# A change to a kernel

A Trainium2 kernel in raw Bass for eight cores. Each change is traced through the code before it is run; then its result is given, and at the end why.

## The inputs

From the reference program:

~~~python
D_MODEL = 2048
BATCH = 1
SEQ = 512
DEPTH = 1
D_A = D_MODEL // 2
D_B = D_MODEL // 2
A_HEADS = 8
A_EXPAND = D_A // A_HEADS
A_DV = D_A // A_HEADS
A_CHUNK = 64
B_HEADS = 16
B_KV_HEADS = 4
B_GROUP = B_HEADS // B_KV_HEADS
B_HEAD_DIM = D_B // B_HEADS
KV_DIM = B_KV_HEADS * B_HEAD_DIM
CMP_BLOCK = 32
CMP_STRIDE = 16
CMP_HIDDEN = 256
SLC_BLOCK = 64
SLC_TOP_N = 16
SLC_WEIGHTS = (1.0, 2.0, 2.0, 2.0, 1.0)
WINDOW = 512
Q_BLOCK = 128
ROPE_THETA = 500000.0
ROPE_DIM = B_HEAD_DIM // 4
D_FF = ((8 * D_MODEL // 3 + 255) // 256) * 256
EPS = 1e-6
NEG_INF = -1e30
FORCE_BONUS = 1e4
IN_SPLITS = (D_A, D_A, D_A, D_A, D_B, KV_DIM, KV_DIM, KV_DIM, KV_DIM, KV_DIM, KV_DIM, 3 * B_HEADS, D_MODEL, D_MODEL)
IN_COLS = 4 * D_A + D_B + 6 * KV_DIM + 3 * B_HEADS + 2 * D_MODEL
kernel_name = "hgrn2_nsa_parallel_hybrid_block"
_drawn_inputs = setup_inputs
def setup_inputs(seed: int = 0) -> dict:
    key = jax.random.key(seed)
    ks = jax.random.split(key, 32)
    L = DEPTH
    def nrm(k, shape, scale):
        return jax.random.normal(k, shape, jnp.float32) * scale
    def gain(k, shape):
        return 1.0 + 0.1 * jax.random.normal(k, shape, jnp.float32)
    flat = CMP_BLOCK * B_HEAD_DIM
    return {
        "x": nrm(ks[0], (BATCH, SEQ, D_MODEL), 1.0),
        "pre_mix_g": gain(ks[1], (L, D_MODEL)),
        "w_in": nrm(ks[2], (L, D_MODEL, IN_COLS), D_MODEL ** -0.5),
        "lb_table": nrm(ks[3], (L + 1, D_A), 0.5),
        "a_norm_g": gain(ks[4], (L, D_A)),
        "cmp_pe_k": nrm(ks[5], (L, CMP_BLOCK, B_HEAD_DIM), 0.1),
        "cmp_w1_k": nrm(ks[6], (L, flat, CMP_HIDDEN), flat ** -0.5),
        "cmp_b1_k": nrm(ks[7], (L, CMP_HIDDEN), 0.01),
        "cmp_w2_k": nrm(ks[8], (L, CMP_HIDDEN, B_HEAD_DIM), CMP_HIDDEN ** -0.5),
        "cmp_b2_k": nrm(ks[9], (L, B_HEAD_DIM), 0.01),
        "cmp_pe_v": nrm(ks[10], (L, CMP_BLOCK, B_HEAD_DIM), 0.1),
        "cmp_w1_v": nrm(ks[11], (L, flat, CMP_HIDDEN), flat ** -0.5),
        "cmp_b1_v": nrm(ks[12], (L, CMP_HIDDEN), 0.01),
        "cmp_w2_v": nrm(ks[13], (L, CMP_HIDDEN, B_HEAD_DIM), CMP_HIDDEN ** -0.5),
        "cmp_b2_v": nrm(ks[14], (L, B_HEAD_DIM), 0.01),
        "w_proj_a": nrm(ks[15], (L, D_A, D_MODEL), D_A ** -0.5),
        "w_proj_b": nrm(ks[16], (L, D_B, D_MODEL), D_B ** -0.5),
        "w_out": nrm(ks[17], (L, D_MODEL, D_MODEL), D_MODEL ** -0.5),
        "post_mix_g": gain(ks[18], (L, D_MODEL)),
        "pre_ffn_g": gain(ks[19], (L, D_MODEL)),
        "w_gate": nrm(ks[20], (L, D_MODEL, D_FF), D_MODEL ** -0.5),
        "w_up": nrm(ks[21], (L, D_MODEL, D_FF), D_MODEL ** -0.5),
        "w_down": nrm(ks[22], (L, D_FF, D_MODEL), D_FF ** -0.5),
        "post_ffn_g": gain(ks[23], (L, D_MODEL)),
    }
def setup_inputs(seed=0):
    import zlib
    import numpy as np
    out = dict(_drawn_inputs(seed))
    spreads = {}
    factors = {'cmp_pe_k': 8.0, 'cmp_b1_k': 64.0, 'cmp_b2_k': 200.0, 'cmp_b1_v': 8.0, 'cmp_b2_v': 8.0}
    for name, (base, spread) in spreads.items():
        noise = np.random.default_rng([zlib.crc32(name.encode()), seed]).standard_normal(out[name].shape)
        drawn = base * np.exp(spread * noise) if base else spread * noise
        out[name] = __import__('jax').numpy.asarray(drawn.astype(out[name].dtype))
    for name, factor in factors.items():
        out[name] = (out[name] * factor).astype(out[name].dtype)
    return out
~~~

## The kernel

This version passes the check below. Parts that the changes do not touch are left out, as marked.

~~~python
from contextlib import ExitStack
import numpy as np
import concourse.bass as bass
from concourse import mybir
F32 = mybir.dt.float32
F32R = mybir.dt.float32r
BF16 = mybir.dt.bfloat16
U32 = mybir.dt.uint32
ALU = mybir.AluOpType
ACT = mybir.ActivationFunctionType
AX = mybir.AxisListType
CORES = 8
P = 128
T = 512
OWN = T // CORES
PAST = T - OWN
D = 2048
DT = D // P
FF = 5632
FT = FF // P
FB = FF // 512
NT = T // P
HEADS = 8
KV = 4
DH = 64
PAIRS = 8
NC = 32
CB = 31
LEVELS = 7
EPS = 1e-6
NEG = -1e30
KB = 1024
UNIT = 1024
# ... lines 34 to 42 stand in the diff
    ("F1", ("sg0", "sg1"), (2, 2, 2, 2, 2, 2, 2, 2)),
    ("K", ("qb0", "qb1"), (2, 2, 2, 2, 2, 2, 2, 2)),
    ("V", ("ma0", "ma1", "ma2", "ma3", "mb0", "mb1", "mb2", "mb3"), (4, 4, 4, 4, 4, 4, 4, 4)),
    ("I0", (), (2, 2, 2, 2, 2, 2, 2, 2)),
    ("I1", (), (2, 2, 2, 2, 2, 2, 2, 2)),
)
ROUND_NAMES = [r[0] for r in ROUNDS]
FILLERS = ["pb0", "pb1", "pb2", "pb3"]
OWN_BANK = {b: 4 - (n + 1) % 2 for n, b in enumerate(FILLERS)}
OWN_BLOCKS = [b for r in ROUNDS for b in r[1] if b[:2] != "w1"] + FILLERS
LATE = ["pa0", "pa1", "pa2", "pa3"]
NEXT_X = ((2,), (3,), (4, 5), (6,), (7,))
FEATURE = ("C", "F0", "F1", "K")
def n_units(name):
    if name[:2] in ("w1", "pa", "pb"):
        return 4
    return FT // 2 if name[0] == "d" else 8
def weight_stream():
    stream, rest = [], []
    for name, own, between in ROUNDS:
        rest += [(b, q) for b in own for q in range(n_units(b))]
# ... lines 64 to 68 left out
    order = FILLERS + LATE + [f"o{j}" for j in range(4)]
    for j in range(FB):
        order += [f"g{j}", f"u{j}"]
    order += [f"d{j}" for j in range(4)]
    for b in order:
        stream += [(b, q) for q in range(n_units(b))]
# ... lines 75 to 82 stand in the diff
    places = {}
    for n, b in enumerate(OWN_BLOCKS):
        end = AT[b, n_units(b) - 1]
        after = [s for s in STREAM[end + 1:] if s[0] in ROUND_NAMES]
# ... lines 87 to 90 left out
        else:
            places[(OWN_BLOCKS + LATE)[n + 1], 2, 0] = b
# ... lines 93 to 95 left out
STEPS = 2 * PAIRS
# ... lines 97 to 99 left out
SPREAD_AT = [("o0", q, 0) for q in (4, 5, 6, 7)] + [("g3", q, 0) for q in (4, 5, 6, 7)]
LAST_SCORE, LAST_VALUE = ("I0", 7), ("I1", 1)
LAST_OWN_X = ("mb3", 7)
# ... lines 103 to 105 left out
def step_of(name, q, s):
    if name in ("I0", "I1"):
        return 16 * int(name[1]) + 2 * q + s
    return None
def hybrid_block(nc, w, x_t, x_own, w_gate, vecs, consts, mask, rope_k, pe, w2, b2, g_post, g_postf, out):
    with ExitStack() as ctx:
        def sem(name):
            return ctx.enter_context(nc.semaphore(name))
# ... lines 114 to 120 stand in the diff
        XH = at("x_hi", [P, DT, T], F32R, 48)
        XL = at("x_lo", [P, DT, T], F32R, 80)
        XO = at("own_x_parts", [P, DT, P], F32R, 112)
        small_at = [120 * KB]
        def small(name, shape, dt=F32):
# ... lines 126 to 128 left out
            assert small_at[0] <= int(Z_AT * KB)
# ... lines 130 to 132 left out
        cmaskb = small("cmp_mask_bf", [P, PAIRS, NC], BF16)
# ... lines 134 to 137 left out
        lbt = small("lb_tmp", [P, 3, HEADS])
        lb = small("lb", [P, HEADS])
        olb = small("one_minus_lb", [P, HEADS])
# ... lines 141 to 163 left out
        def z(name, shape, dt, kb):
            return at(name, shape, dt, Z_AT + kb)
# ... lines 166 to 175 left out
        SM = z("merge_gates", [P, 2, 4, 4, OWN], F32, 0)
# ... lines 177 to 182 left out
        KD = [z("cmp_in_k", [P, KV, T + 2], F32, 28), z("cmp_in_v", [P, KV, T + 2], F32, 36.25)]
# ... lines 184 to 192 left out
        LP = z("prefix", [P, HEADS, OWN], F32, 34)
        KF = z("k_own", [P, HEADS, OWN], F32, 36)
        LX = z("suffix", [P, HEADS, OWN], F32, 38)
# ... lines 196 to 199 left out
        EB = z("decay_all", [P, HEADS, OWN], F32, 42)
        KDT = z("k_rest_by_token", [P, HEADS, NT, P], F32, 12)
        ATT = z("att", [P, HEADS, OWN], F32, 72)
        IT = z("in_by_token", [P, 2, NT, T], F32, 28)
        ST = z("state", [P, HEADS, P], F32, 52)
# ... lines 205 to 211 stand in the diff
        QL = z("q_lo", [P, 2 * PAIRS, OWN], F32R, 68)
        KH = z("keys_hi", [P, T], F32R, 4)
        KS = [z("keys_hi_over_lo", [P, KV, T], F32R, 28), z("keys_lo_over_hi", [P, KV, T], F32R, 44)]
        Vb = z("values", [P, NT, 2, KV, DH], F32, 52)
        PB = [z(f"probs{i}", [P, T], F32, 36 + 2 * i) for i in range(3)]
        PT = [z("probs_t0", [P, NT, P], F32, 42), z("probs_t1", [P, NT, P], F32, 60)]
# ... lines 218 to 238 stand in the diff
        x_in = [sem(f"x_in{i}") for i in range(8)]
        landed = [sem(f"unit_landed{r}") for r in range(RAW_BASE)] + x_in
        wg_in, mask_in_s = sem("wg_in"), sem("mask_landed")
        landed += [wg_in, mask_in_s]
        landed += [sem(f"unit_landed{r}") for r in range(len(landed), RAW_BASE + RAW_MORE)]
        hi_ready, lo_ready, unit_done, bank_done = sem("hi_ready"), sem("lo_ready"), sem("unit_done"), sem("bank_done")
        vec_in, con_in, cmp_in, kcs_in = (sem(n) for n in ("vec_in", "con_in", "cmp_in", "kcs_in"))
        half_summed = sem("half_summed")
        const_ok, x_hi, x_lo, xo_ready, sq_done, ssum_ready, sums_done, std_ready, rstd_ready = (sem(n) for n in (
            "const_ok", "x_hi_ready", "x_lo_ready", "xo_ready", "sq_done", "ssum_ready", "sums_done", "std_ready", "rstd_ready"))
        rdiag_ready, rrow_done, rrow_ready = sem("rdiag_ready"), sem("rrow_done"), sem("rrow_ready")
        lb_shifted, lb_exp, lb_ready = sem("lb_shifted"), sem("lb_exp"), sem("lb_ready")
        parts_hi, parts_lo = sem("parts_hi_ready"), sem("parts_lo_ready")
        glog_done, glog_out, glog_dup, gates_ready = (sem(n) for n in ("glog_done", "glog_out", "glog_dup", "gates_ready"))
        pre_taken, own_taken, own_roped, turn_done, turn_taken = (sem(n) for n in (
            "pre_taken", "own_taken", "own_roped", "turn_done", "turn_taken"))
        hidden_out, hidden_turned = sem("hidden_out"), sem("hidden_turned")
        kd_ready, kd_in, blocks_ready, gelu_done, w2_done, cmp_biased, crot_done, kc_ready, vct_done, vc_ready = (
            sem(n) for n in ("kd_ready", "kd_in", "blocks_ready", "gelu_done", "w2_done",
                             "cmp_biased", "crot_done", "kc_ready", "vct_done", "vc_ready"))
        f_taken, sig_done, kd_done, kdt_done, kdt_ready = (sem(n) for n in (
            "f_taken", "sig_done", "kd_done", "kd_turned", "kdt_ready"))
        own_f, ln_done, px_ready, dec_done, qk_ready, lev_done, att_taken, eb_ready, qe_ready = (sem(n) for n in (
            "own_f_ready", "ln_done", "px_ready", "dec_done", "qk_ready", "lev_done", "att_taken", "eb_ready", "qe_ready"))
        krot_done, k_ready, ks_ready = sem("krot_done"), sem("k_ready"), sem("keys_parts_ready")
# ... lines 264 to 280 stand in the diff
        slot_of, before, use_of = [], [], []
# ... lines 282 to 288 stand in the diff
        for u in range(len(STREAM)):
# ... lines 290 to 297 stand in the diff
            before.append(last.get(r))
            uses[r] = uses.get(r, 1 if RAW_BASE <= r < RAW_BASE + 10 else 0) + 1
            use_of.append(uses[r])
            last[r] = u
        def wait_split(engine, u):
            engine.wait_ge(lo_ready, SPLIT_NO[u] + 1)
# ... lines 304 to 314 left out
        def tiles4(t):
            return t.rearrange("p (a b) -> p a b", a=4)
# ... lines 317 to 389 left out
        def _(pe_):
            def mm(o, l, r, start, stop):
                return nc.tensor.matmul(o, l, r, start=start, stop=stop, skip_group_check=True)
# ... lines 393 to 399 left out
            def turn(name):
                n = OWN_BLOCKS.index(name)
                turn_slot()
                src = ob[n % 2]
# ... lines 404 to 494 left out
            def side(name, q, s):
# ... lines 496 to 583 left out
                if here == ("pb1", 1, 0):
# ... lines 585 to 587 left out
                    for h in range(HEADS):
                        o = ps[:, 7, h * OWN:(h + 1) * OWN]
                        mm(o, ST[:, h, :], QA[:, h, :], True, False)
                        done = mm(o, IT[DH:P, h // 4, NT - 1, (h % 4) * P:(h % 4 + 1) * P], ATT[DH:P, h, :], False, True)
# ... lines 592 to 620 left out
                if here == ("g0", 0, 0):
                    sum_out(3)
                    pe_.wait_ge(late_out, 4)
                    keep_warm(1, 8)
                    for c in range(4):
                        pe_.wait_ge(h_ready, c + 1)
                        if c == 0:
                            pe_.wait_ge(late_taken, 4)
# ... lines 629 to 632 left out
                        o.then_inc(ht_done, 1)
            def turn_late(n):
                pe_.wait_ge(late_out, n + 1)
                if n == 1:
                    pe_.wait_ge(own_taken, len(OWN_BLOCKS))
                if n >= 2:
                    pe_.wait_ge(late_taken, n - 1)
                for c in range(4):
                    o = mm(ps[:, 2 + n % 2, c * OWN:(c + 1) * OWN], ob[n % 2][:, c * P:(c + 1) * P], sum_halves, True, True)
                o.then_inc(late_turned, 1)
            def spread_gain(n):
                if n < 4:
# ... lines 645 to 651 stand in the diff
                row, cols = (GP, GPF)[n // 4], slice(n % 4 * T, (n % 4 + 1) * T)
                mm(ps[0:OWN, n // 4 * 2 + n % 2, :], ones[0:1, 0:OWN], row[0:1, cols], True, True).then_inc(gain_spread, 1)
            def sum_out(j):
                pe_.wait_ge(o_out, j + 1)
                if j == 0:
                    pe_.wait_ge(oa_ready, 1)
                if j >= 2:
                    pe_.wait_ge(o_sq, j - 1)
                    pe_.wait_ge(o_gained, j - 1)
                mm(ps[0:OWN, 6 + j % 2, :], sum_halves, ob[j % 2][:], True, True).then_inc(o_summed, 1)
            def turn_gate(j):
                pe_.wait_ge(gate_out, j + 1)
                if j < 2:
                    pe_.wait_ge(o_sq, 4)
                    pe_.wait_ge(o_gained, 4)
                else:
                    pe_.wait_ge(hid_ready, j - 1)
                for c in range(4):
                    o = mm(ps[:, 6 + j % 2, c * OWN:(c + 1) * OWN], og[j % 2][:, c * P:(c + 1) * P], sum_halves, True, True)
                o.then_inc(gate_turned, 1)
            def turn_up(j):
                pe_.wait_ge(up_out, j + 1)
# ... lines 674 to 683 left out
            def all_tokens(u, name, q):
                hi_w, lo_w = whi[SPLIT_NO[u] % SPLIT_RING], low[slot_of[u]]
                rnd = ROUND_NAMES.index(name)
                if (name, q) == ("C", 0):
                    for part, (w, x) in enumerate(((hi_w, XH), (hi_w, XL), (lo_w, XH))):
# ... lines 689 to 695 left out
                        for k in range(2):
                            for c in range(4):
                                done = mm(ps[:, c, :], w[:, k * T + c * P:k * T + (c + 1) * P], x[:, k, :], part + k == 0, False)
                    done.then_inc(unit_done, 1)
                    return
                for j in range(2):
# ... lines 702 to 707 left out
                    for c in range(4):
# ... lines 709 to 711 left out
                        if name in FEATURE:
                            ws = slice(j * T + c * P, j * T + (c + 1) * P)
                            mm(o, hi_w[:, ws], XH[:, k, :], k == 0, False)
                            mm(o, hi_w[:, ws], XL[:, k, :], False, False)
                            done = mm(o, lo_w[:, ws], XH[:, k, :], False, k == DT - 1)
                        else:
                            ws, tok = slice(j * T, (j + 1) * T), slice(c * P, (c + 1) * P)
                            mm(o, XH[:, k, tok], hi_w[:, ws], k == 0, False)
                            mm(o, XH[:, k, tok], lo_w[:, ws], False, False)
                            done = mm(o, XL[:, k, tok], hi_w[:, ws], False, k == DT - 1)
                        if k == DT - 1 and c < 3:
                            done.then_inc(bank_done, 1)
# ... lines 724 to 743 stand in the diff
                wait_split(pe_, u)
                if q == 0:
                    pe_.wait_ge(parts_lo, PARTS.index("cmp0") + x + 1)
# ... lines 747 to 749 left out
                for jl in range(4):
                    j = 4 * q + jl
                    ws = slice(2 * P * jl, 2 * P * (jl + 1))
                    hi, lo = (t[x][:, j].rearrange("p a b -> p (a b)") for t in (RH, RL))
                    mm(o, hi, hi_w[:, ws], j == 0, False)
                    mm(o, hi, lo_w[:, ws], False, False)
                    done = mm(o, lo, hi_w[:, ws], False, j == 15)
                done.then_inc(unit_done, 1)
            pe_.wait_ge(const_ok, 1)
            keep_warm(7, 16)
            for u, (name, q) in enumerate(STREAM):
                if name in ROUND_NAMES:
                    all_tokens(u, name, q)
                elif name in OWN_BLOCKS:
                    n = OWN_BLOCKS.index(name)
                    if name == "qa0":
                        pe_.wait_ge(xo_ready, q + 1)
                    if q == 0:
                        if name in OWN_BANK:
                            pe_.wait_ge(pre_taken, 28)
# ... lines 770 to 788 stand in the diff
                        pe_.wait_ge(turn_taken, turns[0])
# ... lines 790 to 806 stand in the diff
                        elif j == 1:
                            pe_.wait_ge(o_out, 4)
                        else:
# ... lines 810 to 818 stand in the diff
                        if j == 0:
                            pe_.wait_ge(gate_out, FB)
                        elif j == 1:
                            pe_.wait_ge(up_out, FB)
# ... lines 823 to 833 stand in the diff
            act_fn = nc.scalar.activation
            def load_root():
                act_fn(root_warm[:], zero[:], ACT.Sqrt)
            def split_hi(n):
# ... lines 838 to 840 left out
                r = slot_of[u]
                if n >= SPLIT_RING:
                    act.wait_ge(unit_done, SPLIT_UNITS[n - SPLIT_RING] + 1)
                act.wait_ge(landed[r], 16 * use_of[u])
                act_fn(whi[n % SPLIT_RING][:], raw[r][:], ACT.Copy).then_inc(hi_ready, 1)
# ... lines 846 to 914 left out
            def take_hidden(x):
                act.wait_ge(unit_done, AT[("w1k", "w1v")[x], 3] + 1)
                if x:
                    act.wait_ge(hidden_turned, 1)
                act_fn(CH[:], ps[0:KV * CB, 6 + x, 0:2 * P], ACT.Copy).then_inc(hidden_out, 1)
# ... lines 920 to 932 left out
            def norm_square(src, n, j, done, summed):
                act.wait_ge(summed, j + 1)
                act_fn(junk[:], src, ACT.Square, accum_out=ssq[:, n, j:j + 1]).then_inc(done, 1)
                act.drain()
# ... lines 937 to 945 stand in the diff
                    for g in NEXT_X[q]:
                        round_x(g)
                if here == ("C", 5):
                    act.wait_ge(wg_in, 16)
                    act_fn(wgs[:, :, 0], wgf[:], ACT.Copy).then_inc(parts_hi, 1)
# ... lines 951 to 953 left out
                if here in (("pb1", 0), ("o2", 0), ("d0", 4)):
# ... lines 955 to 961 left out
                if here == ("C", 7):
                    act.wait_ge(rrow_done, 1)
                    act_fn(RSTD[:], ps[:, 6, :], ACT.Copy).then_inc(rrow_ready, 1)
# ... lines 965 to 1012 left out
                if here == ("V", 6):
                    turned()
                    prob_turn[-1] = turns[0]
                    act_fn(flat(PCT[:, 0:4, :]), ps[0:NC, 5, :], ACT.Copy)
                    act_fn(flat(PCT[:, 4:8, :]), ps[0:NC, 7, :], ACT.Copy).then_inc(turn_taken, 1)
# ... lines 1018 to 1030 left out
                    else:
                        round_keys(int(what[1]))
                if here == ("I1", 2):
# ... lines 1034 to 1041 stand in the diff
                    act_fn(flat(ST[:, 4 * half:4 * half + 4, :]), ps[:, 6 + half, :], ACT.Copy).then_inc(st_ready, 1)
                if here == ("pb1", 1):
                    act.wait_ge(ro_done, 1)
                    act_fn(OSQ[:], ps[:, 7, :], ACT.Square).then_inc(osq_ready, 1)
# ... lines 1046 to 1053 stand in the diff
                    act.wait_ge(turn_done, turn_no[OWN_BLOCKS[n - 2 if n < 2 else -1]])
# ... lines 1055 to 1064 stand in the diff
                    act.wait_ge(gain_spread, n + 1)
                    act_fn(row[:, cols], ps[0:OWN, n // 4 * 2 + n % 2, :], ACT.Copy).then_inc(gain_ready, 1)
                if name[0] == "o" and q == 2 and name != "o0":
                    j = int(name[1]) - 1
                    norm_square(ps[0:OWN, 6 + j % 2, :], 0, j, o_sq, o_summed)
                if name[0] == "o" and q == 7:
                    j = int(name[1])
                    act.wait_ge(unit_done, AT[name, 7] + 1)
                    if j < 2:
                        act.wait_ge(late_turned, 3 + j)
                    else:
                        act.wait_ge(o_summed, j - 1)
                    act_fn(ob[j % 2][:], ps[:, 4 + j % 2, :], ACT.Copy).then_inc(o_out, 1)
# ... lines 1078 to 1085 stand in the diff
                    act.drain()
                if here == ("g0", 6):
                    norm_root(1)
                    act.wait_ge(rh_half, 5)
                    act_fn(rh[DH:P, :], rn[0:OWN, 1:2], ACT.Copy)
                    act_fn(rh[0:DH, :], rn[0:OWN, 1:2], ACT.Copy).then_inc(rh_ready, 1)
                if name[0] == "g" and q == 7:
                    j = int(name[1:])
                    act.wait_ge(unit_done, AT[name, 7] + 1)
                    if j < 2:
                        act.wait_ge(o_summed, 3 + j)
                        act.wait_ge(rh_ready, 1)
                    else:
                        act.wait_ge(gate_turned, j - 1)
                    act_fn(og[j % 2][:], ps[:, 4 * (j % 2), :], ACT.Identity, scale=rh[:]).then_inc(gate_out, 1)
                if name[0] == "u" and q == 3:
                    j = int(name[1:])
                    act.wait_ge(gate_turned, j + 1)
# ... lines 1104 to 1113 stand in the diff
                if name[0] == "d" and q == FT // 2 - 1:
                    j = int(name[1])
                    act.wait_ge(unit_done, AT[name, q] + 1)
                    if j < 2:
                        act.wait_ge(gate_turned, FB - 1 + (1 - j))
                        act.wait_ge(gate_turned, FB)
                    else:
                        act.wait_ge(d_summed, j - 1)
                    act_fn(ob[j % 2][:], ps[:, j % 2, :], ACT.Copy).then_inc(d_out, 1)
# ... lines 1123 to 1131 left out
            for u, (name, q) in enumerate(STREAM):
                if not DIRECT[u]:
                    split_hi(SPLIT_NO[u] + LEAD)
# ... lines 1135 to 1138 left out
        def _(dve):
            tt, ts, stt = nc.vector.tensor_tensor, nc.vector.tensor_scalar, nc.vector.scalar_tensor_tensor
            MUL, ADD, SUB, MAX = ALU.mult, ALU.add, ALU.subtract, ALU.max
            def then():
                dve.drain()
# ... lines 1144 to 1153 left out
            def lo_part(dst, src, hi, ready, n, done):
                dve.wait_ge(ready, n)
                tt(dst, src, hi.bitcast(F32), SUB).then_inc(done, 1)
# ... lines 1157 to 1170 left out
            def blocks(x):
                dve.wait_ge(kd_in, 64)
                dve.wait_ge(cmp_in, 48)
                for kv in range(KV):
                    for jh in range(2):
                        src = KD[x][:, kv, 1 + 16 * jh:1 + 16 * jh + 16 * CB].rearrange("p (n s) -> p s n", s=16)[:, 0:16:2, :]
# ... lines 1177 to 1262 left out
            def side(name, q):
# ... lines 1264 to 1319 left out
                if here == ("F1", 0):
                    dve.wait_ge(crot_done, 1)
                    c, s = (con[0:DH, k:k + NC].unsqueeze(1).to_broadcast([DH, KV, NC]) for k in (K_CC, K_SC))
                    bank = ps[0:DH, 6, 384:T].rearrange("p (a b) -> p a b", a=KV)
# ... lines 1324 to 1371 left out
                if name == "V" and 1 <= q <= 4:
# ... lines 1373 to 1376 left out
                    bank = ps[:, 7, :]
# ... lines 1378 to 1387 left out
                if here == ("V", 5):
# ... lines 1389 to 1401 left out
                    tt(PC[:], PC[:], csum[:].unsqueeze(2).to_broadcast([P, PAIRS, NC]), MUL).then_inc(pc_ready, 1)
                for s in range(2):
                    k = step_of(name, q, s)
                    if k is not None:
# ... lines 1406 to 1409 left out
                        if 0 <= k - VALUE_LAG < STEPS and (k - VALUE_LAG) % 2:
                            hp = (k - VALUE_LAG) // 2
                            dve.wait_ge(v_done, 2 * hp + 2)
                            dve.tensor_copy(OBF[:, hp, :], ps[:, 7, 0:OWN]).then_inc(o_ready, 1)
                if here in SPLIT_AT:
                    what = SPLIT_AT[here]
                    if what == "q":
                        for half in range(2):
                            dve.wait_ge(cs_done, 1)
                            dve.wait_ge(parts_hi, PARTS.index("q") + 1)
                            v = slice(8 * half, 8 * half + 8)
                            o = tt(QL[:, v, :], QT[:, v, :], QH[half][:].bitcast(F32), SUB)
                        o.then_inc(parts_lo, 1)
# ... lines 1423 to 1430 stand in the diff
                    dve.wait_ge(osq_ready, 1)
                    gain = vec[:, V_AN:V_AN + HEADS].unsqueeze(2).to_broadcast([P, HEADS, OWN])
                    tt(OAF[:], tiles8(ps[:, 7, :]), gain, MUL)
                    then()
                    tt(OAF[:], OAF[:], SGA[:], MUL)
                if here == ("pb1", 3):
                    dve.wait_ge(ostd_ready, 1)
                    dve.reciprocal(ors[:], ors[:])
                    then()
                    for c in range(4):
                        ts(OD[:, c], ident, ors[:, c:c + 1], None, MUL).then_inc(rdiag_ready, 1)
# ... lines 1442 to 1463 stand in the diff
                    dve.wait_ge(o_sq, 4)
                    nc.vector.tensor_reduce(tot[:, 0:1], ssq[:, 0, :], AX.X, ADD).then_inc(tot_ready, 1)
                    gain_out(3)
                    dve.wait_ge(nstd_ready, 1)
                    dve.reciprocal(rn[0:OWN, 0:1], tot[:, 0:1])
                    dve.wait_ge(gp_in, 32)
                    then()
                    for c in range(4):
                        v = H[:, c * T:(c + 1) * T]
# ... lines 1473 to 1484 stand in the diff
                    dve.wait_ge(nstd_ready, 2)
                    dve.reciprocal(rn[0:OWN, 1:2], tot[:, 1:2]).then_inc(rh_half, 1)
                if name[0] == "u" and q == 7:
                    j = int(name[1:])
                    dve.wait_ge(unit_done, AT[name, 7] + 1)
                    dve.wait_ge(rh_ready, 1)
                    if j >= 2:
                        dve.wait_ge(up_turned, j - 1)
                    ts(ou[j % 2][:], ps[:, 4 * (j % 2) + 1, :], rh[:], None, MUL).then_inc(up_out, 1)
                if q == 2 and (here == ("d0", 2) or (name[0] == "g" and name != "g0")):
# ... lines 1495 to 1506 stand in the diff
            def gain_out(j):
                dve.wait_ge(o_sq, j + 1)
                dve.wait_ge(gain_ready, j + 1)
                tt(H[:, j * T:(j + 1) * T], ps[0:OWN, 6 + j % 2, :], GP[:, j * T:(j + 1) * T], MUL).then_inc(o_gained, 1)
# ... lines 1511 to 1524 left out
            for u, (name, q) in enumerate(STREAM):
                if not DIRECT[u]:
                    split_lo(SPLIT_NO[u] + LEAD)
# ... lines 1528 to 1613 left out
    for core in range(CORES):
# ... lines 1615 to 1632 left out
~~~

## The check

Each version is built for the chip and then run in the instruction-level simulator with its race detector on. The run must end, and the outputs must be finite and agree with the reference within bounds. A version can fail by a data race, a semaphore race, a deadlock, NaN or inf, wrong values, a read of memory that it has not written, or a refusal by the build. The simulator fills memory that was never written with NaN and refuses most reads of bytes that still belong to an earlier tile. The race detector takes semaphore waits and drains, with what follows from them, as order. Queue order serves between TensorE's matmuls and transposes, except in the row-tile case below; on another engine it does not order a compute instruction's write after an earlier compute instruction's read, whatever the distance. It also counts as data races, when nothing orders them, two engines on one PSUM bank and 32-partition quadrant, reads included; two matmuls from different row tiles of one tiling mode into one bank and quadrant; and two Pool instructions in which different Q7 cores both read or both write the same 16 partitions, the cores being counted from each operand's start partition. A wait on an engine's compute instruction covers its earlier compute instructions. Most reads of SBUF or PSUM bytes last written under another tensor's name are refused, padding included.

## Change 1, to the kernel above

~~~diff
--- before.py
+++ after.py
@@ -34,9 +34,8 @@
 SPLIT_RING = 4
 LEAD = SPLIT_RING - 1
 RAW_BASE = 12 - SPLIT_RING
-RAW_MORE = 23
+RAW_MORE = 27
 Z_AT = 129.8125
-DIRECT_EVERY = 8
 ROUNDS = (
     ("C", ("qa0",), (0, 0, 1, 1, 1, 1, 2, 2)),
     ("F0", ("qa1", "w1k", "w1v"), (2, 2, 2, 2, 2, 2, 2, 2)),
@@ -75,8 +74,8 @@
     return stream
 STREAM = weight_stream()
 AT = {s: u for u, s in enumerate(STREAM)}
-FIRST_LATE = AT["I1", 7] + 1
-DIRECT = [u >= FIRST_LATE and (u - FIRST_LATE) % DIRECT_EVERY == 2 for u in range(len(STREAM))]
+FIRST_LATE = AT["pb0", 0]
+DIRECT = [u >= FIRST_LATE for u in range(len(STREAM))]
 SPLIT_UNITS = [u for u in range(len(STREAM)) if not DIRECT[u]]
 SPLIT_NO = {u: n for n, u in enumerate(SPLIT_UNITS)}
 def turn_places():
@@ -114,7 +113,7 @@
         base = 16512
         def at(name, shape, dt, kb):
             return nc.alloc_sbuf_tensor_at(name, shape, dt, offset=base + int(kb * KB))
-        slot_at = [4 * (SPLIT_RING + r) for r in range(RAW_BASE)] + [48 + 4 * r for r in range(18)] + [121, Z_AT + 44, Z_AT + 48, Z_AT + 68, Z_AT + 74]
+        slot_at = [4 * (SPLIT_RING + r) for r in range(RAW_BASE)] + [48 + 4 * r for r in range(18)] + [121, Z_AT + 44, Z_AT + 48, Z_AT + 68, Z_AT + 74, 0, 4, 8, 12]
         raw = [at(f"w_raw{r}", [P, UNIT], F32, kb) for r, kb in enumerate(slot_at)]
         low = [at(f"w_lo{r}", [P, UNIT], F32R, kb) for r, kb in enumerate(slot_at)]
         whi = [at(f"w_hi{r}", [P, UNIT], F32R, 4 * r) for r in range(SPLIT_RING)]
@@ -205,7 +204,6 @@
         OSQ = z("o_sq", [P, T], F32, 60)
         OD = z("o_rstd_diagonal", [P, 4, P], F32, 18)
         OAF = z("oa", [P, HEADS, OWN], F32, 16)
-        OAS = z("oa_parts", [P, HEADS, P], F32R, 52)
         kcs = z("rope_k", [P, 2, T], F32, 52)
         Kb = z("keys", [P, KV, T], F32, 44)
         QH = [z("q_hi_first", [P, PAIRS, OWN], F32R, 76), z("q_hi_second", [P, PAIRS, OWN], F32R, 6)]
@@ -218,21 +216,17 @@
         PC = z("probs_cmp", [P, PAIRS, NC], F32, 40)
         PCT = z("probs_cmp_t", [NC, PAIRS, P], F32, 72)
         OBF = z("ob", [P, PAIRS, OWN], F32, 66)
-        OBS = z("ob_parts", [P, PAIRS, P], F32R, 56)
         YB = z("gated_b", [P, 4, 4, OWN], F32, 12)
-        MF = z("merged", [P, 2, 4, OWN], F32, 16)
-        MS = z("merged_parts", [P, DT, P], F32R, 20)
+        MS = z("merged", [P, DT, OWN], F32, 20)
         XR = z("x_own", [OWN, D], F32, 28)
         GP = z("g_post", [OWN, D], F32, 36)
         H = z("h", [OWN, D], F32, 56)
         GPF = z("g_postf", [OWN, D], F32, 0)
-        XF = z("h_parts", [P, DT, P], F32R, 64)
-        HGF = z("h_gained", [P, 2, 4, OWN], F32, 28)
-        HS = z("hidden_parts", [P, FT, P], F32R, 12)
+        XF = z("h_gained", [P, DT, OWN], F32, 64)
+        HS = z("hidden", [P, FT, OWN], F32, 12)
         og = [ob[0], ob[1]]
         ou = [z(f"up_out{i}", [P, T], F32, 36 + 2 * i) for i in range(2)]
         SL = z("silu", [P, 2, 4 * OWN], F32, 40)
-        HF = z("hidden", [P, 2, 4 * OWN], F32, 42)
         junk = z("junk", [OWN, T], F32, 54)
         Y = z("y", [OWN, D], F32, 36)
         ps = ctx.enter_context(nc.psum_tensor("ps", [P, 8, T], F32))
@@ -264,17 +258,17 @@
         cs_done, cmax_ready, cexp_done, pc_ready = (sem(n) for n in ("cs_done", "cmax_ready", "cexp_done", "pc_ready"))
         s_done, max_ready, exp_done, p_ready, v_done, o_ready, v_ready = (sem(n) for n in (
             "s_done", "max_ready", "exp_done", "p_ready", "v_done", "o_ready", "v_ready"))
-        ob_hi, ob_lo, st_done, st_ready, it_ready, ro_done, osq_ready, omean_done, ostd_ready, oa_ready, oa_hi, oa_lo = (
-            sem(n) for n in ("ob_hi_ready", "ob_lo_ready", "st_done", "st_ready", "it_ready", "ro_done", "osq_ready",
-                             "omean_done", "ostd_ready", "oa_ready", "oa_hi_ready", "oa_lo_ready"))
-        late_out, late_turned, late_taken, m_ready, m_hi, m_lo = (sem(n) for n in (
-            "late_out", "late_turned", "late_taken", "m_ready", "m_hi_ready", "m_lo_ready"))
+        st_done, st_ready, it_ready, ro_done, osq_ready, omean_done, ostd_ready, oa_ready = (
+            sem(n) for n in ("st_done", "st_ready", "it_ready", "ro_done", "osq_ready",
+                             "omean_done", "ostd_ready", "oa_ready"))
+        late_out, late_turned, late_taken, m_ready = (sem(n) for n in (
+            "late_out", "late_turned", "late_taken", "m_ready"))
         gp_in, gpf_in, gain_spread, gain_ready = sem("gp_and_x_in"), sem("gpf_in"), sem("gain_spread"), sem("gain_ready")
-        o_out, o_summed, o_sq, o_gained, tot_ready, nstd_ready, h_ready, ht_done, hg_ready, h_hi, h_lo, rh_half, rh_ready = (
+        o_out, o_summed, o_sq, o_gained, tot_ready, nstd_ready, h_ready, ht_done, hg_ready, rh_half, rh_ready = (
             sem(n) for n in ("o_out", "o_summed", "o_sq", "o_gained", "tot_ready", "nstd_ready", "h_ready", "ht_done",
-                             "hg_ready", "h_hi_ready", "h_lo_ready", "rh_half", "rh_ready"))
-        gate_out, up_out, gate_turned, up_turned, silu_done, hid_ready, hid_hi, hid_lo = (sem(n) for n in (
-            "gate_out", "up_out", "gate_turned", "up_turned", "silu_done", "hid_ready", "hid_hi_ready", "hid_lo_ready"))
+                             "hg_ready", "rh_half", "rh_ready"))
+        gate_out, up_out, gate_turned, up_turned, silu_done, hid_ready = (sem(n) for n in (
+            "gate_out", "up_out", "gate_turned", "up_turned", "silu_done", "hid_ready"))
         d_out, d_summed, d_sq, d_gained, y_ready, stored = (sem(n) for n in (
             "d_out", "d_summed", "d_sq", "d_gained", "y_ready", "stored"))
         block = ctx.enter_context(nc.Block())
@@ -282,7 +276,8 @@
         last, uses = {}, {}
         ring = list(range(RAW_BASE))
         freed = {AT["I1", q]: [RAW_BASE + q, RAW_BASE + 8 + q] for q in range(8)}
-        for reader, slots in ((LAST_OWN_X, (16, 17)), (LAST_SCORE, (18, 19, 20, 21)), (LAST_VALUE, (22,))):
+        for reader, slots in ((LAST_OWN_X, (16, 17)), (LAST_SCORE, (18, 19, 20, 21)), (LAST_VALUE, (22,)),
+                              (LAST_OWN_X, (23, 24, 25, 26))):
             freed[AT[reader]] = [RAW_BASE + r for r in slots] + freed.get(AT[reader], [])
         freed_by = {r: reader for reader, slots in freed.items() for r in slots}
         added = 0
@@ -290,8 +285,6 @@
             slots = freed.pop(u - RAW_BASE - added, [])
             ring = slots + ring
             added += len(slots)
-            if u == AT["g0", 0]:
-                ring.remove(RAW_BASE + 21)
             r = ring.pop(0)
             ring.append(r)
             slot_of.append(r)
@@ -645,7 +638,7 @@
                     pe_.wait_ge(late_out, 4)
                     pe_.wait_ge(gp_in, 32)
                 else:
-                    pe_.wait_ge(h_lo, 4)
+                    pe_.wait_ge(hg_ready, 4)
                     pe_.wait_ge(gpf_in, 16)
                 if n % 4 >= 2:
                     pe_.wait_ge(gain_ready, n - 1)
@@ -724,20 +717,21 @@
                 done.then_inc(unit_done, 1)
             def own_tokens(u, name, q, parts, bank, last_q):
                 side(name, q, 0)
-                if DIRECT[u]:
-                    pe_.wait_ge(landed[slot_of[u]], 16 * use_of[u])
-                else:
-                    wait_split(pe_, u)
+                wait_split(pe_, u)
                 for j in range(2):
                     ws = slice(j * T, (j + 1) * T)
                     k = 2 * q + j
                     end = q == last_q and j == 1
-                    if DIRECT[u]:
-                        done = mm(ps[:, bank, :], parts[:, k, :].bitcast(F32), raw[slot_of[u]][:, ws], k == 0, end)
-                    else:
-                        hi_w, lo_w = whi[SPLIT_NO[u] % SPLIT_RING], low[slot_of[u]]
-                        mm(ps[:, bank, :], parts[:, k, :], hi_w[:, ws], k == 0, False)
-                        done = mm(ps[:, bank, :], parts[:, k, :], lo_w[:, ws], False, end)
+                    hi_w, lo_w = whi[SPLIT_NO[u] % SPLIT_RING], low[slot_of[u]]
+                    mm(ps[:, bank, :], parts[:, k, :], hi_w[:, ws], k == 0, False)
+                    done = mm(ps[:, bank, :], parts[:, k, :], lo_w[:, ws], False, end)
+                done.then_inc(unit_done, 1)
+            def own_whole(u, name, q, tokens, bank, last_q):
+                side(name, q, 0)
+                pe_.wait_ge(landed[slot_of[u]], 16 * use_of[u])
+                for j in range(2):
+                    done = mm(ps[OWN * j:OWN * (j + 1), bank, :], tokens[:, 2 * q + j, :],
+                              raw[slot_of[u]][:, j * T:(j + 1) * T], q == 0, q == last_q)
                 done.then_inc(unit_done, 1)
             def hidden_cmp(u, x, q):
                 hi_w, lo_w = whi[SPLIT_NO[u] % SPLIT_RING], low[slot_of[u]]
@@ -770,19 +764,22 @@
                             pe_.wait_ge(own_taken, n - 1)
                         else:
                             pe_.wait_ge(own_taken, n)
-                    if name == "pb0" and q == 0:
-                        pe_.wait_ge(ob_lo, 1)
-                    own_tokens(u, name, q, OBS if name[:2] == "pb" else XO, OWN_BANK.get(name, 4), n_units(name) - 1)
+                    if name[:2] == "pb":
+                        if name == "pb0" and q == 0:
+                            pe_.wait_ge(o_ready, PAIRS)
+                        own_whole(u, name, q, OBF, OWN_BANK[name], 3)
+                    else:
+                        own_tokens(u, name, q, XO, 4, 7)
                 elif name in ("w1k", "w1v"):
                     hidden_cmp(u, ("w1k", "w1v").index(name), q)
                 elif name in LATE:
                     n = LATE.index(name)
                     if name == "pa0" and q == 0:
                         pe_.wait_ge(pre_taken, 28)
-                        pe_.wait_ge(oa_lo, 1)
+                        pe_.wait_ge(oa_ready, 1)
                     if q == 0 and n >= 2:
                         pe_.wait_ge(late_out, n - 1)
-                    own_tokens(u, name, q, OAS, n % 2, 3)
+                    own_whole(u, name, q, OAF, n % 2, 3)
                 elif name[0] == "o":
                     j = int(name[1])
                     if j == 0 and q == 0:
@@ -790,17 +787,15 @@
                         pe_.wait_ge(own_taken, len(OWN_BLOCKS))
                     if j >= 2 and q == 0:
                         pe_.wait_ge(o_out, j - 1)
-                    if j == 0 and q % 2 == 0 and q < 6:
-                        pe_.wait_ge(m_lo, q // 2 + 1)
-                    if j == 0 and q == 6:
-                        pe_.wait_ge(m_lo, 4)
-                    own_tokens(u, name, q, MS, 4 + j % 2, 7)
+                    if j == 0 and q % 2 == 0:
+                        pe_.wait_ge(m_ready, q // 2 + 1)
+                    own_whole(u, name, q, MS, 4 + j % 2, 7)
                 elif name[0] in "gu":
                     j = int(name[1:])
                     if name == "g0" and q == 0:
                         side(name, 0, 0)
                     if j == 0 and name[0] == "g" and q % 2 == 0:
-                        pe_.wait_ge(h_lo, q // 2 + 1)
+                        pe_.wait_ge(hg_ready, q // 2 + 1)
                     if q == 0:
                         if j == 0:
                             pe_.wait_ge(late_out, 4)
@@ -810,9 +805,9 @@
                             pe_.wait_ge(gate_out if name[0] == "g" else up_out, j - 1)
                     bank = 4 * (j % 2) + (name[0] == "u")
                     if (name, q) == ("g0", 0):
-                        own_tokens(u, "first", q, XF, bank, 7)
+                        own_whole(u, "first", q, XF, bank, 7)
                     else:
-                        own_tokens(u, name, q, XF, bank, 7)
+                        own_whole(u, name, q, XF, bank, 7)
                 else:
                     j = int(name[1])
                     if q == 0:
@@ -823,11 +818,9 @@
                         else:
                             pe_.wait_ge(d_out, j - 1)
                     own_wait = min(q // 2 + 1, FB)
-                    if j == 0 and q % 2 == 0 and own_wait < FB:
-                        pe_.wait_ge(hid_lo, own_wait)
-                    if j == 0 and q == 20:
-                        pe_.wait_ge(hid_lo, FB)
-                    own_tokens(u, name, q, HS, j % 2, FT // 2 - 1)
+                    if j == 0 and q % 2 == 0:
+                        pe_.wait_ge(hid_ready, own_wait)
+                    own_whole(u, name, q, HS, j % 2, FT // 2 - 1)
             sum_down(3)
         @block.scalar
         def _(act):
@@ -937,9 +930,6 @@
             def norm_root(n):
                 act.wait_ge(tot_ready, n + 1)
                 act_fn(tot[:, n:n + 1], tot[:, n:n + 1], ACT.Sqrt, bias=eps[0:OWN, 0:1], scale=1.0 / D).then_inc(nstd_ready, 1)
-            def hi_part(dst, src, ready, n, done):
-                act.wait_ge(ready, n)
-                act_fn(dst, src, ACT.Copy).then_inc(done, 1)
             def side(name, q):
                 here = (name, q)
                 if name == "C" and q <= 4:
@@ -1034,8 +1024,6 @@
                     act.drain()
                     for m in (SM[:, 0], SM[:, 1, 0:2]):
                         act_fn(m, m, ACT.Sigmoid)
-                if here == ("I1", 3):
-                    hi_part(OBS[:, :, 0:OWN], OBF[:], o_ready, PAIRS, ob_hi)
                 if here in (("pb0", 0), ("pb0", 2)):
                     half = q // 2
                     act.wait_ge(st_done, half + 1)
@@ -1046,8 +1034,6 @@
                 if here == ("pb1", 3):
                     act.wait_ge(omean_done, 1)
                     act_fn(ors[:], ps[:, 6, 0:4], ACT.Sqrt, bias=eps[:, 0:1], scale=1.0 / P).then_inc(ostd_ready, 1)
-                if here == ("pb2", 3):
-                    hi_part(OAS[:, :, 0:OWN], OAF[:], oa_ready, 1, oa_hi)
                 if name in LATE and q == 3:
                     n = LATE.index(name)
                     act.wait_ge(unit_done, AT[name, 3] + 1)
@@ -1055,10 +1041,6 @@
                     if n >= 2:
                         act.wait_ge(late_turned, n - 1)
                     act_fn(ob[n % 2][:], ps[:, n % 2, :], ACT.Copy).then_inc(late_out, 1)
-                if q == 3 and (name in LATE[1:] or name == "o0"):
-                    j = LATE.index(name) - 1 if name != "o0" else 3
-                    act.wait_ge(m_ready, j + 1)
-                    act_fn(MS[:, 4 * j:4 * j + 4, 0:OWN], MF[:, j % 2], ACT.Copy).then_inc(m_hi, 1)
                 if (name, q, 0) in SPREAD_AT:
                     n = SPREAD_AT.index((name, q, 0))
                     row, cols = (GP, GPF)[n // 4], slice(n % 4 * T, (n % 4 + 1) * T)
@@ -1078,8 +1060,6 @@
                 if here == ("g0", 0):
                     norm_square(ps[0:OWN, 7, :], 0, 3, o_sq, o_summed)
                     norm_root(0)
-                    for c in range(4):
-                        hi_part(XF[:, 4 * c:4 * c + 4, 0:OWN], HGF[:, c % 2], hg_ready, c + 1, h_hi)
                 if name == "g0" and 2 <= q <= 5:
                     c = q - 2
                     act_fn(junk[:], H[:, c * T:(c + 1) * T], ACT.Square, accum_out=ssq[:, 1, c:c + 1]).then_inc(rh_half, 1)
@@ -1104,10 +1084,6 @@
                     if j >= 2:
                         act.wait_ge(hid_ready, j - 1)
                     act_fn(SL[:, j % 2, :], ps[:, 6 + j % 2, 0:4 * OWN], ACT.Silu).then_inc(silu_done, 1)
-                if here == ("d0", 3) or (name[0] == "g" and name != "g0" and q == 3):
-                    j = int(name[1:]) - 1 if name[0] == "g" else FB - 1
-                    act.wait_ge(hid_ready, j + 1)
-                    act_fn(HS[:, 4 * j:4 * j + 4, 0:OWN], tiles4(HF[:, j % 2, :]), ACT.Copy).then_inc(hid_hi, 1)
                 if name[0] == "d" and q == 2 and name != "d0":
                     j = int(name[1]) - 1
                     norm_square(ps[0:OWN, 2 + j % 2, :], 2, j, d_sq, d_summed)
@@ -1423,8 +1399,6 @@
                     else:
                         v = Kb[:, int(what[1]), :]
                         lo_part(v, v, KH[:], parts_hi, PARTS.index(what) + 1, parts_lo)
-                if here == ("I1", 3):
-                    lo_part(OBS[:, :, OWN:P], OBF[:], OBS[:, :, 0:OWN], ob_hi, 1, ob_lo)
                 if here in (("I0", 7), ("I1", 7)):
                     take_in(int(name[1]))
                 if here == ("pb1", 2):
@@ -1442,22 +1416,16 @@
                 if here == ("pb2", 2):
                     dve.wait_ge(rrow_done, 2)
                     tt(OAF[:], OAF[:], tiles8(ps[:, 6, :]), MUL).then_inc(oa_ready, 1)
-                if here == ("pb3", 0):
-                    lo_part(OAS[:, :, OWN:P], OAF[:], OAS[:, :, 0:OWN], oa_hi, 1, oa_lo)
                 if here == ("pa1", 0):
                     dve.wait_ge(turn_taken, all_turns)
                     tt(YB[:], YB[:], SM[:, 1], MUL)
                 if q == 2 and (name in LATE[1:] or name == "o0"):
                     j = LATE.index(name) - 1 if name != "o0" else 3
                     dve.wait_ge(late_turned, j + 1)
-                    if j >= 2:
-                        dve.wait_ge(m_lo, j - 1)
-                    tt(MF[:, j % 2], tiles4(ps[:, 2 + j % 2, 0:4 * OWN]), SM[:, 0, j], MUL).then_inc(late_taken, 1)
-                    then()
-                    tt(MF[:, j % 2], MF[:, j % 2], YB[:, j], ADD).then_inc(m_ready, 1)
-                if q == 3 and (name in LATE[1:] or name == "o0"):
-                    j = LATE.index(name) - 1 if name != "o0" else 3
-                    lo_part(MS[:, 4 * j:4 * j + 4, OWN:P], MF[:, j % 2], MS[:, 4 * j:4 * j + 4, 0:OWN], m_hi, j + 1, m_lo)
+                    m = MS[:, 4 * j:4 * j + 4, :]
+                    tt(m, tiles4(ps[:, 2 + j % 2, 0:4 * OWN]), SM[:, 0, j], MUL).then_inc(late_taken, 1)
+                    then()
+                    tt(m, m, YB[:, j], ADD).then_inc(m_ready, 1)
                 if name[0] == "o" and q == 2 and name != "o0":
                     gain_out(int(name[1]) - 1)
                 if here == ("g0", 0):
@@ -1473,12 +1441,8 @@
                         stt(v, v, rn[0:OWN, 0:1], XR[:, c * T:(c + 1) * T], MUL, ADD).then_inc(h_ready, 1)
                     for c in range(4):
                         dve.wait_ge(ht_done, c + 1)
-                        if c >= 2:
-                            dve.wait_ge(h_lo, c - 1)
                         g2 = vec[:, V_PREF + 4 * c:V_PREF + 4 * c + 4].unsqueeze(2).to_broadcast([P, 4, OWN])
-                        tt(HGF[:, c % 2], tiles4(ps[:, 2 + c, 0:4 * OWN]), g2, MUL).then_inc(hg_ready, 1)
-                        then()
-                        lo_part(XF[:, 4 * c:4 * c + 4, OWN:P], HGF[:, c % 2], XF[:, 4 * c:4 * c + 4, 0:OWN], h_hi, c + 1, h_lo)
+                        tt(XF[:, 4 * c:4 * c + 4, :], tiles4(ps[:, 2 + c, 0:4 * OWN]), g2, MUL).then_inc(hg_ready, 1)
                 if here == ("g0", 6):
                     dve.wait_ge(rh_half, 4)
                     nc.vector.tensor_reduce(tot[:, 1:2], ssq[:, 1, :], AX.X, ADD).then_inc(tot_ready, 1)
@@ -1495,12 +1459,7 @@
                     j = int(name[1:]) - 1 if name[0] == "g" else FB - 1
                     dve.wait_ge(up_turned, j + 1)
                     dve.wait_ge(silu_done, j + 1)
-                    if j >= 2:
-                        dve.wait_ge(hid_lo, j - 1)
-                    tt(HF[:, j % 2, :], SL[:, j % 2, :], ps[:, 6 + j % 2, 4 * OWN:8 * OWN], MUL).then_inc(hid_ready, 1)
-                if here == ("d0", 3) or (name[0] == "g" and name != "g0" and q == 3):
-                    j = int(name[1:]) - 1 if name[0] == "g" else FB - 1
-                    lo_part(HS[:, 4 * j:4 * j + 4, OWN:P], tiles4(HF[:, j % 2, :]), HS[:, 4 * j:4 * j + 4, 0:OWN], hid_hi, j + 1, hid_lo)
+                    tt(HS[:, 4 * j:4 * j + 4, :], tiles4(SL[:, j % 2, :]), tiles4(ps[:, 6 + j % 2, 4 * OWN:8 * OWN]), MUL).then_inc(hid_ready, 1)
                 if name[0] == "d" and q == 2 and name != "d0":
                     gain_down(int(name[1]) - 1)
             all_turns = len(OWN_BLOCKS) + 1 + STEPS
~~~

### Trace

1. Hunks in order.
- `RAW_MORE` 23→27; `DIRECT_EVERY` goes; `FIRST_LATE = AT["pb0", 0]`, and every later unit is direct.
- `slot_at` gains 0, 4, 8, 12 KB.
- `OAS`, `OBS`, `MF`, `HGF`, `HF` go; `MS`, `XF`, `HS` become F32 with OWN columns.
- Ten hi/lo semaphores go.
- Slots 23..26 are freed by `LAST_OWN_X`; the removal of slot 21 at `g0` goes.
- `spread_gain` waits on `hg_ready`.
- `own_tokens` keeps only the split path; `own_whole` is new.
- PE waits become `o_ready`, `oa_ready`, `m_ready`, `hg_ready`, `hid_ready`.
- ACT loses `hi_part` and its calls; DVE loses the late `lo_part` calls and writes `MS`, `XF`, `HS` directly.

2. Slot counts. `slot_at` has 8 + 18 + 5 + 4 = 35 entries, and `RAW_BASE + RAW_MORE` = 8 + 27 = 35. `landed` holds 8 + 8 + 2 = 18 entries before the final range, which fills 18..34. New slots 31..34 start their use count at 0, so a first use waits for 16. Four semaphores come and ten go. The counts agree.

3. The new slots lie exactly on `whi[0..3]` (`4 * r` KB). Can a DMA overwrite a live `whi`? The slots are freed by unit `("mb3", 7)`. V has 64 own units and between-counts of 32; I0 and I1 take 16 each, so the own units end with `mb3,7` at I1's last between-group.

4. Does `I1,7` precede `mb3,7`? The loop body at 64 to 68 is left out. The printed constants help: the old `DIRECT` took its first unit at `AT["I1", 7] + 1 + 2`, and the new text names `pb0` instead of `I1,7 + 1`. Both fit a stream of `I1,7`, `mb3,6`, `mb3,7`, `pb0,0`, with the between-units after each round unit. On that reading `mb3,7` is the last split unit. This is an inference from the constants, and a residual risk.

5. On that order, PE waits through `wait_split` for `lo_ready` of each of the last split units, so ACT's `whi` write and DVE's subtraction are complete before PE reads. `unit_done` of `mb3,7` covers all earlier PE reads. `freed_by` carries the new slots with that reader. The line that makes the DMA wait is left out, but the table it is built from is printed.

6. Ring arithmetic by hand. `LAST_SCORE` adds 4; `I1,0..7` add 16, with `LAST_VALUE` adding one more at `I1,1`; total 21. After the pop at `I1,7` (two slots), the key value steps to `I1,7-1`, then `I1,7`, `+1`, `+2` = `mb3,7`, so the last key is met. Its list is `[31,32,33,34,24,25]`, used by units 29 and more after the reader. Each load waits for an older unit only, so no cycle arises.

7. Slot 21 (Z+68..72) stays in the ring. Old `XF` was 16·128·4 = 8 KB at Z+64, reaching 72. New `XF` is 16·64·4 = 4 KB, Z+64..68. The removal is no longer needed.

8. `own_whole`: for j = 0 the output is `ps[0:64, bank, :]`, for j = 1 `ps[64:128, bank, :]`. Lhs is [128, 64] F32, rhs [128, 512] F32, and the output is one bank. Is the second `start` destructive? The Trainium skill's PSUM page limits a clear to the bank and the quadrants written; quadrants 0-1 and 2-3 are disjoint. Both matmuls use all 128 rows, so they are not different row tiles. Closed.

9. Meaning. Formerly the halves were hi and lo token parts; now they are even-k and odd-k sums of whole tokens. `sum_halves` adds partition t and t+64 in every turn and sum, and `rh` is written to both halves with the same per-token values. Indices: `pb`/`pa` q 0..3 give k 0..7 of 8; `o`, `g`, `u` q 0..7 give 0..15 of 16; `d` q 0..21 gives 0..43 of 44. Every k appears once.

10. `OBF` (Z+66..68) must now live until `pb3`. DVE writes it under that name with `o_ready` per pair; PE waits `o_ready >= PAIRS`. `XF` overwrites its span at `g0`, after `ht_done`, a later PE instruction. The printed tensors of the pb phase (`ST` 52..56, `OSQ` 60..62, `ATT` 72..74, slots at 68 and 74) miss it. Offsets in the left-out declarations cannot be checked.

11. `OAF` (Z+16..18) must live until `pa3`. The old `MF` at 16..20 would have overwritten it at `pa1,2`, but `MF` is gone: `MS` is now Z+20..24 and `YB` 12..16. PE waits `oa_ready` 1, raised by the last in-place multiply. `HS` reaches Z+16 much later, behind `up_turned`. Closed.

12. Does losing the `ob_lo`/`oa_lo` waits remove an order for PSUM? `pb0` goes to bank 3, `pa0` to bank 0; both still have `pre_taken` 28, which is seven rounds of four banks. `pb` blocks still have the `own_taken` waits. `turn_late(1)`, on bank 3, waits for `own_taken` of all blocks. No bank is exposed in the printed lines.

13. `MS`: the first multiply writes `m` and raises `late_taken`, `then()` drains, the add rewrites `m` and raises `m_ready`. PE waits 1, 2, 3, 4 at `o0` q = 0, 2, 4, 6, matching blocks of four k. Block 3 is produced at DVE `o0,2`, where the old chain ended at `o0,3`; the PE wait is still at q = 6. No new cycle.

14. `XF`: PE waits `hg_ready` 1..4 at `g0` q = 0, 2, 4, 6. The DVE result reads one PSUM operand and writes SBUF. The removed `h_lo` wait guarded the two-deep `HGF`; each c now has its own block. `g1` and `u1` reuse banks 4 and 5 after `hg_ready` 4 has been waited for, and `spread_gain` reuses banks 2 and 3 behind the same count. Closed.

15. `HS` is 44·64·4 = 11 KB, Z+12..23. DVE multiplies `SL` by the PSUM half and raises `hid_ready`. ACT's reuse of `SL` and PE's of banks 6 and 7 already wait for `hid_ready >= j - 1`. At `d0`, waits run 1 at q = 0, 10 at q = 18, 11 at q = 20; the eleventh comes from DVE `d0,2`, before that need. Overlaid `YB`, `OAF`, `MS` were last read before PE steps that `up_turned` covers. The drop of `hid_lo` matches the loss of `HF`.

16. Slot semaphores for direct units: PE waits `landed` at 16 times the use, and the slot's next load depends on `before`'s `unit_done`, so two DMAs never share a semaphore in flight. `split_hi` and `split_lo` are called only for non-direct units. Their end-of-list guard on `SPLIT_NO[u] + LEAD` is left out; the loop over the last split units ran past the list before too.

17. Weighing: no fault appears in the printed lines. The riskiest new access is the DMA into slots at 0..12 KB over `whi`; `freed_by` with `LAST_OWN_X` closes it provided `mb3,7` is the last split unit, as the stream constants indicate. Unseen declarations around Z+66 are the next risk. The forecast is a pass.

Verdict before the run: it passes the check (chance of passing: 82 in 100).

### Result

The version failed with a data race.

~~~text
RaceCondition: Single-core race (core 0)
WRITE(h_226) without proper synchronization with prior op READ(h_226) which is Activation instruction #351, but this WRITE is only synchronized with Activation instructions through #350.
Prior Instruction I-6476 : ACT Activation out=[dt.float32@junk_233_set:[[512, 64], [1, 512]], dt.float32@square_sums_151_set+4:[[12, 64], [1, 1]]] in=[dt.float32@h_226_set:[[2048, 64], [1, 512]], 0, 1, 0] func=ActivationFunctionType.Square  update:S[rh_half]++1
Current Instruction I-7572 : DVE TensorScalarPtr out=[dt.float32@h_226_set:[[2048, 64], [1, 512]]] in=[dt.float32@h_226_set:[[2048, 64], [1, 512]], dt.float32@rstd_norms_153_set:[[3, 64], [1, 1]], dt.float32@x_own_224_set:[[2048, 64], [1, 512]]] op0=AluOpType.mult reverse0=False op1=AluOpType.add reverse1=False apply_transpose=False is_tensor_scalar_addr=False is_scalar_tensor_tensor=True is_tensor_tensor_scan=False negate_second_output=False  update:S[h_ready]++1
~~~

## Trying a fix

The DVE instruction, which raises `h_ready`, is the in-place `stt` on `H` at `("g0", 0)`. The earlier reader, Activation #351, raises `rh_half`: it is the first square of `H`, at `("g0", 2)`. DVE's wait `nstd_ready >= 1` orders it only after the root in `norm_root(0)`, which fits #350. ACT has no wait between the two, so it squares `H` before the residual is added. The removed `hi_part` loop waited for `hg_ready` 1 to 4, and that count follows `ht_done` and the four `h_ready` increments. Removing that loop took the order away. The repair must hold each square until its own slice is final. Waiting for `h_ready >= c + 1` at the square names the producer directly. The other dropped ACT waits have printed successors: `late_turned`, `tot_ready`, and `hid_ready >= j - 1` for `SL`.

~~~diff
--- before.py
+++ after.py
@@ -1063,4 +1063,5 @@
                 if name == "g0" and 2 <= q <= 5:
                     c = q - 2
+                    act.wait_ge(h_ready, c + 1)
                     act_fn(junk[:], H[:, c * T:(c + 1) * T], ACT.Square, accum_out=ssq[:, 1, c:c + 1]).then_inc(rh_half, 1)
                     act.drain()
~~~

Slice c is final when `h_ready` reaches c + 1, so each square now follows its write. DVE needs only `nstd_ready` 1, raised earlier by ACT, and the landed inputs, so no cycle arises. `h_ready` rises on DVE alone and PE already waits on it the same way. No space or total changes. What remains is a second fault later in the gate, up or down phases, where removed waits may have ordered left-out lines; that risk looks small. Chance of passing: 85 in 100.

The patched version passed the check.

The run confirms the fix: with the wait added, the race is gone and no second fault shows. The patched version was not run on a chip. It cures the fault and gives up only an overlap that was never valid, a square running ahead of its own slice of `H`. The four waits were tested together, not one by one. The argument against a cycle named too few of DVE's waits: at `("g0", 0)` DVE also waits for `o_sq` 4 and `gain_ready` 4, but ACT raises both before the squares, so the conclusion stands. The printed lines show no other place to mend.

## Why change 1 failed

A wait in front of an instruction also orders what that engine does later. Before the change, ACT's `hg_ready` waits in the `g0` loop, made for the copy into `XF`, protected the squares of `H` as well; this follows from the printed waits. On a chip (not run) the engines run independently, as the Trainium skill's overview states, so ACT can square `H` before its scaling and residual, spoiling `ssq` and `rh`: real harm, by the code.

The trace in hindsight. Step 14 went wrong by omission. It treated the vanished waits as guards of `HGF` alone ("The removed `h_lo` wait guarded the two-deep `HGF`") and checked only PE's new `hg_ready` waits. Step 1 had recorded that "ACT loses `hi_part` and its calls", yet no step listed what ACT's `hg_ready` wait ordered besides the copy into `XF`. No step visited the `ACT.Square` of `H`, which the diff shows as unchanged context directly under the deleted loop.

Step 17 therefore falls with "no fault appears in the printed lines"; it ranked the slots over `whi` as the main risk. Step 11 has one wrong extent: the old `MF` held 2·4·64·4 bytes, or 2 KB, so it lay at Z+16..18 and not at 16..20. It still covered `OAF`, so the step's conclusion holds.

To carry over. When a change removes a semaphore wait, with or without the instruction it was made for, check each later read and write on that same engine for an access elsewhere that only the removed wait, through its chain of increments, had ordered before it.
